# A change to a kernel

A Trainium2 kernel in raw Bass. Each change is traced through the code before it is run; then its result is given, and at the end why.

## The inputs

From the reference program:

~~~python
D_MODEL = 1024
BATCH = 1
SEQ = 512
DEPTH = 1
CHUNK = 64
CONV_WIDTH = 512
CONV_KERNEL = 31
RWKV_WIDTH = 512
RWKV_HEAD = 64
RWKV_HEADS = RWKV_WIDTH // RWKV_HEAD
LORA_W = 64
LORA_A = 64
LORA_G = 128
N_EXPERTS = 64
TOP_K = 8
N_GROUPS = 8
TOPK_GROUPS = 4
D_EXPERT = 256
D_SHARED = 256
ROUTED_SCALE = 2.5
EXPERT_BLOCK = 256
RMS_EPS = 1e-6
LN_EPS = 1e-5
GN_EPS = 64e-5
COL_CONV = 2 * CONV_WIDTH
COL_RWKV = 3 * RWKV_WIDTH + LORA_W + LORA_A + LORA_G
COL_GATE = 2 * D_MODEL
D_IN = COL_CONV + COL_RWKV + COL_GATE
kernel_name = 'hybrid_conv_rwkv7_moe_stream_encoder'
_drawn_inputs = setup_inputs
def setup_inputs(seed: int = 0) -> dict:
    key = jax.random.key(seed)
    keys = jax.random.split(key, 40)
    counter = [0]
    def nk():
        k = keys[counter[0]]
        counter[0] += 1
        return k
    def nrm(shape, scale):
        return jax.random.normal(nk(), shape, jnp.float32) * scale
    def gain(shape):
        return 1.0 + nrm(shape, 0.05)
    L, D, CW, RW = DEPTH, D_MODEL, CONV_WIDTH, RWKV_WIDTH
    return {
        'x': nrm((BATCH, SEQ, D), 1.0),
        'c': nrm((BATCH, D), 1.0),
        'w_ada': nrm((L, D, 6 * D), 0.5 * D ** -0.5),
        'b_ada': nrm((L, 6 * D), 0.02),
        'norm_mix_pre': gain((L, D)),
        'norm_mix_post': gain((L, D)),
        'norm_ffn_pre': gain((L, D)),
        'norm_ffn_post': gain((L, D)),
        'w_in': nrm((L, D, D_IN), D ** -0.5),
        'mu_shift': jax.random.uniform(nk(), (L, COL_RWKV), jnp.float32),
        'conv_w': nrm((L, CONV_KERNEL, CW), CONV_KERNEL ** -0.5),
        'conv_b': nrm((L, CW), 0.02),
        'conv_ln_g': gain((L, CW)),
        'conv_ln_b': nrm((L, CW), 0.02),
        'p_conv': nrm((L, CW, D), CW ** -0.5),
        'w0': nrm((L, RW), 1.0) - 1.5,
        'w2': nrm((L, LORA_W, RW), LORA_W ** -0.5),
        'a0': nrm((L, RW), 0.5),
        'a2': nrm((L, LORA_A, RW), 0.5 * LORA_A ** -0.5),
        'g2': nrm((L, LORA_G, RW), LORA_G ** -0.5),
        'k_k': 0.85 + nrm((L, RW), 0.05),
        'k_a': gain((L, RW)),
        'r_k': nrm((L, RWKV_HEADS, RWKV_HEAD), 0.1),
        'gn_g': gain((L, RW)),
        'gn_b': nrm((L, RW), 0.02),
        'p_rwkv': nrm((L, RW, D), RW ** -0.5),
        'w_o': nrm((L, D, D), D ** -0.5),
        'w_router': nrm((L, D, N_EXPERTS), D ** -0.5),
        'b_router': nrm((L, N_EXPERTS), 0.01),
        'we_gate': nrm((L, N_EXPERTS, D, D_EXPERT), D ** -0.5),
        'we_up': nrm((L, N_EXPERTS, D, D_EXPERT), D ** -0.5),
        'we_down': nrm((L, N_EXPERTS, D_EXPERT, D), D_EXPERT ** -0.5),
        'ws_gate': nrm((L, D, D_SHARED), D ** -0.5),
        'ws_up': nrm((L, D, D_SHARED), D ** -0.5),
        'ws_down': nrm((L, D_SHARED, D), D_SHARED ** -0.5),
    }
def setup_inputs(seed=0):
    import zlib
    import numpy as np
    out = dict(_drawn_inputs(seed))
    spreads = {}
    factors = {'norm_ffn_post': 4.123, 'conv_b': 2.874, 'conv_ln_b': 3.646, 'k_k': 3.247, 'gn_b': 5.184}
    for name, (base, spread) in spreads.items():
        noise = np.random.default_rng([zlib.crc32(name.encode()), seed]).standard_normal(out[name].shape)
        drawn = base * np.exp(spread * noise) if base else spread * noise
        out[name] = __import__('jax').numpy.asarray(drawn.astype(out[name].dtype))
    for name, factor in factors.items():
        out[name] = (out[name] * factor).astype(out[name].dtype)
    return out
~~~

## The kernel

This version passes the check below. Parts that the changes do not touch are left out, as marked.

~~~python
from contextlib import ExitStack
import concourse.bass as bass
from concourse import mybir
F32 = mybir.dt.float32
F32R = mybir.dt.float32r
BF16 = mybir.dt.bfloat16
I32 = mybir.dt.int32
U32 = mybir.dt.uint32
ALU = mybir.AluOpType
ACT = mybir.ActivationFunctionType
AX = mybir.AxisListType
P = 128
D = 1024
S = 512
KD = D // P
# ... lines 16 to 26 left out
DE = 256
# ... lines 28 to 50 left out
    def sem(self, name):
        self.semaphores.append(self.nc.alloc_semaphore(name=name))
        return self.semaphores[-1]
# ... lines 54 to 84 left out
PAIR = 2 * P
FIRST = 4
DIRECT = 2
# ... lines 88 to 96 left out
def project(nc, w, keep, mix):
    with ExitStack() as stack:
# ... lines 99 to 107 left out
        w_hi = m.sb("w_hi", [P, 2, KD, PAIR], F32R)
# ... lines 109 to 158 left out
        def exact(ap):
            return ap.bitcast(F32)
# ... lines 161 to 186 left out
        def _(pool):
# ... lines 188 to 196 left out
            for b in range(len(Z_TILES) // 2):
                pool.wait_ge(s_whi, b + 1)
                pool.tensor_tensor(pair(ring_lo, b), pair(ring, b), exact(w_hi[:, b % 2, :, :]), ALU.subtract).then_inc(s_wlo, 1)
        @block.scalar
        def _(act):
# ... lines 202 to 229 left out
            def split(b):
# ... lines 231 to 233 left out
                act.activation(w_hi[:, b % 2, :, :], pair(ring, b), ACT.Copy).then_inc(s_whi, 1)
# ... lines 235 to 263 left out
        def _(pe):
# ... lines 265 to 323 left out
            for n, (s, t) in enumerate(Z_TILES):
# ... lines 325 to 334 left out
                for k in range(KD):
# ... lines 336 to 338 left out
                    for i, (weights, h) in enumerate(((w_hi[:, n // 2 % 2, k, cs], h_hi), (w_hi[:, n // 2 % 2, k, cs], h_lo),
# ... lines 340 to 348 left out
        def _(dve):
# ... lines 350 to 356 left out
            def ada_partial(i):
# ... lines 358 to 361 left out
                first = DIRECT if i < FIRST else 0
                for k in range(first, KD):
                    c_k = keep.silu_c[:, k:k + 1]
                    if k == first:
                        last = nc.vector.tensor_scalar(acc[:, i % 2, :], ring[:, slot, k, :], c_k, None, ALU.mult)
                    else:
                        last = nc.vector.scalar_tensor_tensor(out=acc[:, i % 2, :], in0=ring[:, slot, k, :], scalar=c_k,
# ... lines 369 to 397 left out
            for k in range(KD):
# ... lines 399 to 402 left out
                nc.vector.tensor_tensor(h_lo[:, k, :], hT[:, k, :], exact(h_hi[:, k, :]), ALU.subtract).then_inc(s_hlo, 1)
            def conv_taps(first, end):
                for product in range(first, end):
# ... lines 406 to 436 left out
def rwkv(nc, w, keep, mix):
    with ExitStack() as stack:
# ... lines 439 to 950 left out
        def _(dve):
# ... lines 952 to 965 left out
            for r in range(RT_):
                link.wait(done[r])
                chunks = cum[:, r, :].rearrange("p (c t) -> p c t", c=NT)
                done[r] = link.sign(V.tensor_tensor(chunks, chunks, wide(mid[:, r, :].unsqueeze(2), [P, NT, P]), ALU.subtract))
            for r in range(RT_):
                link.wait(done[r])
                V.tensor_tensor(sg[:, r, :], cum[:, r, :], sg[:, r, :], ALU.subtract).then_inc(s_cc, 1)
# ... lines 973 to 1090 left out
            def conv_centre(r):
                V.tensor_tensor(co[:, r, :], co[:, r, :], conv_stat[:, :], ALU.subtract).then_inc(s_cd, 1)
# ... lines 1093 to 1321 left out
def route(nc, w, keep, moe):
    with ExitStack() as stack:
# ... lines 1324 to 1353 left out
        colf, before = m.sb("colf4", [P, P]), m.sb("before", [P, P])
# ... lines 1355 to 1369 left out
        def _(sp):
# ... lines 1371 to 1377 left out
            for b in range(moe.RING):
# ... lines 1379 to 1417 left out
        def _(pe):
# ... lines 1419 to 1458 left out
            def places():
# ... lines 1460 to 1473 left out
            places()
# ... lines 1475 to 1482 left out
        def _(dve):
            link = Link(dve, s_v)
            V = nc.vector
            def hidden(t):
# ... lines 1487 to 1506 left out
            hidden(0)
# ... lines 1508 to 1515 left out
            hidden(1)
# ... lines 1517 to 1539 left out
            hidden(2)
# ... lines 1541 to 1546 left out
            link(V.tensor_tensor(rank[:, :, :], rank[:, :, :], sel[:, :, :], ALU.subtract))
# ... lines 1548 to 1551 left out
            for j in range(3):
                link(V.tensor_copy(parts[:, :, :, j], whole))
                if j < 2:
                    link(V.tensor_tensor(whole, whole, parts[:, :, :, j], ALU.subtract))
            hidden(3)
            dve.wait_ge(s_pos, 1)
            link(V.tensor_scalar(left[:, :, :], sel[:, :, :], -1.0, 4.0 * S, ALU.add, ALU.mult))
            link.sign(V.tensor_tensor(moe.place[:, :, :], left[:, :, :],
                                      bank[0][:, 0:NT * NE].rearrange("p (t e) -> p t e", t=NT), ALU.add))
            link(V.tensor_copy(cnt[:, :], bank[1][:, 0:NE]))
            link(V.tensor_scalar(more[:, :], cnt[:, :], float(P), None, ALU.is_gt))
            for j in range(2, NT):
                link(V.tensor_scalar(part[:, :], cnt[:, :], float(j * P), None, ALU.is_gt))
                link(V.tensor_tensor(more[:, :], more[:, :], part[:, :], ALU.add))
            link(V.tensor_tensor_scan(ends[:, :], keep.ones[:, 0:NE], more[:, :], float(NE), ALU.mult, ALU.add))
            link(V.tensor_copy(moe.n_blocks[0:1, :], ends[0:1, NE - 1:NE]))
            link(V.tensor_scalar(done_[:, :], ends[:, :], pf[:, 0:1], None, ALU.is_le))
            link(V.tensor_tensor(part[:, :], done_[:, :], more[:, :], ALU.mult))
            link(V.tensor_reduce(bf[:, 2:3], done_[:, :], AX.X, ALU.add))
            link(V.tensor_reduce(bf[:, 3:4], part[:, :], AX.X, ALU.add))
            link(V.tensor_scalar(bf[:, 3:4], bf[:, 3:4], -1.0, pf[:, 0:1], ALU.mult, ALU.add))
            link(V.tensor_scalar(bf[:, 3:4], bf[:, 3:4], float(1 - NE), float(P), ALU.add, ALU.mult))
            link(V.tensor_scalar(bf[:, 2:3], bf[:, 2:3], float(NE - 1), None, ALU.min))
            link(V.tensor_scalar(part[:, 0:1], pf[:, :], float(NE), None, ALU.is_lt))
            link(V.tensor_scalar(bf[:, 3:4], bf[:, 3:4], 0.0, float(S - P), ALU.max, ALU.min))
            link(V.tensor_scalar(part[:, 1:2], part[:, 0:1], -1.0, 1.0, ALU.mult, ALU.add))
            link(V.tensor_tensor(bf[:, 1:2], bf[:, 3:4], part[:, 1:2], ALU.mult))
            link(V.tensor_tensor(bf[:, 2:3], bf[:, 2:3], part[:, 1:2], ALU.mult))
            link(V.tensor_tensor(part[:, 2:3], pf[:, :], part[:, 0:1], ALU.mult))
            V.tensor_tensor(bf[:, 0:1], bf[:, 2:3], part[:, 2:3], ALU.add).then_inc(s_blk, 1)
            dve.wait_ge(s_blkp, 1)
            link(V.tensor_copy(moe.blocks[0:1, :, :].rearrange("p a b -> p (a b)"), bank[2][0:1, 0:2 * P]))
def plan_experts(nc, m, w, keep, moe):
    moe.RING = 4
    with ExitStack() as first_use:
        raw = Memory(nc, first_use)
        gate_up = [moe.x1] + [raw.sb(f"gate_up{i}", [P, NT, D]) for i in range(1, moe.RING)]
    low = [moe.low0] + [m.sb(f"gate_up_low{i}", [P, 2, KD, DE], F32R) for i in range(1, moe.RING)]
    moe.gate_up = [t[:, :, :].rearrange("p a d -> p (a d)").rearrange("p (j k n) -> p j k n", j=2, k=KD) for t in gate_up]
    moe.low = low
    moe.down = m.sb("down_ring", [P, moe.RING, 2, D])
    moe.place = m.sb("place", [P, NT, NE])
    moe.parts = m.sb("table_parts", [P, NT, NE, 3, 3], BF16)
    moe.iota = m.sb("iota", [P, S])
    moe.xg = m.sb("xg", [P, 4, D])
    moe.blocks = m.sb("blocks", [1, 2, P], I32)
    moe.n_blocks = m.sb("n_blocks", [1, 1], I32)
    moe.offsets = m.sb("offsets", [P, 2])
    moe.s_gate_up = [m.sem(f"expert_gate_up{i}_in") for i in range(moe.RING)]
    moe.s_down = [m.sem(f"expert_down{i}_in") for i in range(moe.RING)]
    moe.rows = nc.dram_tensor("expert_rows", (S * TOPK, D), F32, kind="Internal").ap()
    halves = [w["we_gate"][0].rearrange("e (p k) n -> e p k n", k=KD), w["we_up"][0].rearrange("e (p k) n -> e p k n", k=KD)]
    last = w["we_down"][0].rearrange("e (p k) n -> e p k n", k=2)
    def of(part, expert):
        return part[expert] if isinstance(expert, int) else part[bass.ds(expert, 1)].rearrange("a p k n -> (a p) k n")
    def load_gate_up(engine, expert, slot):
        for j, part in enumerate(halves):
            engine.dma_start(moe.gate_up[slot][:, j, :, :], of(part, expert)).then_inc(moe.s_gate_up[slot], 16)
    def load_down(engine, expert, slot):
        engine.dma_start(moe.down[:, slot, :, :], of(last, expert)).then_inc(moe.s_down[slot], 16)
    moe.load_gate_up, moe.load_down = load_gate_up, load_down
def experts(nc, w, keep, moe):
    with ExitStack() as stack:
        m = Memory(nc, stack)
        RING = moe.RING
        hot = m.sb("hot", [P, 2, NT, P], BF16)
        column = m.sb("column", [P, 2, NT, 9], BF16)
        number = m.sb("number", [P, 4, 3])
        tokens = m.sb("tokens", [P, 4, 1], U32)
        row_ids = m.sb("row_ids", [P, 4, 1], U32)
        x_hi, x_lo = m.sb("x_hi", [P, 2, KD, P], F32R), m.sb("x_lo", [P, 2, KD, P], F32R)
        w_hi = m.sb("gate_up_high", [P, 2, 2, KD, DE], F32R)
        sig = m.sb("sig5", [P, 2, DE])
        hid = m.sb("hid", [P, 2, DE])
        hT = m.sb("hT5", [P, 2, 2, P])
        y = m.sb("y5", [P, 2, D])
        carrier = m.sb("carrier", [1, 2])
        px = [m.bank(f"px{i}") for i in range(2)]
        pgu = [m.bank(f"p_gate_up{i}") for i in range(2)]
        py = [m.bank(f"py{i}") for i in range(2)]
        ph, pid = m.bank("ph"), m.bank("pid")
        s_gather, s_scatter = m.sem("p5_gather_may_start"), m.sem("p5_scatter_may_start")
        s_hot = m.sem("p5_one_hot")
        s_hi, s_lo, s_loP = m.sem("p5_weights_high"), m.sem("p5_weights_low"), m.sem("p5_weights_low_by_pool")
        s_id = m.sem("p5_numbers_product")
        s_sum = m.sem("p5_numbers_whole")
        s_num, s_rows = m.sem("p5_token_numbers"), m.sem("p5_row_numbers")
        s_xg = [m.sem(f"p5_gathered{i}") for i in range(4)]
        s_x = m.sem("p5_x_turned")
        s_xhi, s_xlo = m.sem("p5_x_high"), m.sem("p5_x_low")
        s_gu = m.sem("p5_gate_up")
        s_sig, s_t, s_hid = m.sem("p5_sigmoid"), m.sem("p5_silu"), m.sem("p5_hidden")
        s_h, s_hA = m.sem("p5_hidden_turned"), m.sem("p5_hiddenT")
        s_y, s_yA, s_yV = m.sem("p5_down"), m.sem("p5_y_by_scalar"), m.sem("p5_y_by_vector")
        s_x1 = m.sem("p5_x1_in")
        s_out = [m.sem(f"p5_scattered{i}") for i in range(2)]
# ... lines 1648 to 1654 stand in the diff
            return slice(i * KD // PIECES, (i + 1) * KD // PIECES)
        def steps(engine, stages, last=None):
            most = max(lead for lead, _ in stages)
            for i in range(-most, 4):
                for lead, code in stages:
                    if i + lead >= 0 and (i >= 0 or i + lead < lead):
                        code(i + lead, i + lead, True)
            with engine.Fori(1, MAIN // 4) as turn:
                for u in range(4):
                    for lead, code in stages:
                        code(4 * turn + (u + lead), u + lead, True)
            count = engine.value_load(moe.n_blocks[0:1, 0:1], min_val=NE, max_val=MAXB)
            with engine.Fori(MAIN // 4, STEPS // 4) as turn:
                with engine.If(4 * turn < count):
                    for u in range(4):
                        for lead, code in stages:
                            with engine.If(4 * turn + (u + lead) < count):
                                code(4 * turn + (u + lead), u + lead, False)
                                if last is not None and lead == 0:
                                    last(4 * turn + u, u)
        def split_of(engine, semaphore, b, i):
            engine.wait_ge(semaphore, PIECES * b + (i + 1))
        def taken(engine, semaphore, b, back):
            if isinstance(b, int) and b < back:
                return
            engine.wait_ge(semaphore, b - back + 1)
        def slot_done(engine, semaphores, b, u, per):
            if isinstance(b, int):
                engine.wait_ge(semaphores[b % 4], per * (b // 4 + 1))
            else:
                engine.wait_ge(semaphores[u % 4], per // 4 * b + (per - per // 4 * (u % 4)))
        def scattered(engine, b, u):
            if isinstance(b, int):
                engine.wait_ge(s_out[b % 2], 16 * (b // 2 + 1))
            else:
                engine.wait_ge(s_out[u % 2], 8 * b + (16 - 8 * (u % 2)))
        def left(engine, b, u):
            if isinstance(b, int) and b < 2:
                return
            scattered(engine, b - 2, u % 2)
        @block.sync
        def _(sp):
            with sp.Fori(1, NE // RING) as turn:
                for u in range(RING):
                    sp.wait_ge(s_gu, RING * turn + (u - RING + 1))
                    moe.load_gate_up(sp, RING * turn + u, u)
                    sp.wait_ge(s_y, RING * turn + (u - RING + 1))
                    moe.load_down(sp, RING * turn + u, u)
            count = sp.value_load(moe.n_blocks[0:1, 0:1], min_val=NE, max_val=MAXB)
            with sp.Fori(NE // RING, STEPS // RING) as turn:
                with sp.If(RING * turn < count):
                    for u in range(RING):
                        with sp.If(RING * turn + u < count):
                            expert = sp.value_load(moe.blocks[0:1, 0, bass.ds(RING * turn + u, 1)], min_val=0, max_val=NE - 1)
                            sp.wait_ge(s_gu, RING * turn + (u - RING + 1))
                            moe.load_gate_up(sp, expert, u)
                            sp.wait_ge(s_y, RING * turn + (u - RING + 1))
                            moe.load_down(sp, expert, u)
            sp.wait_ge(s_y, count)
            sp.dma_start(moe.x1[:, :, :], keep.x1_dram.rearrange("(t p) d -> p t d", p=P)).then_inc(s_x1, 16)
            sp.wait_ge(s_x1, 16)
        @block.gpsimd
        def _(pool):
            last_token, last_row = pool.to_reg(S - 1), pool.to_reg(S * TOPK - 1)
            def carry_wait(semaphore, b, place):
                taken(pool, semaphore, b, 1)
                nc.gpsimd.tensor_tensor(carrier[0:1, place:place + 1], moe.offsets[0:1, 0:1], moe.offsets[0:1, 0:1],
                                        ALU.add).then_inc(semaphore, 1)
            def gather(b, u, first):
                pool.wait_ge(s_num, b + 1)
                taken(pool, s_x, b, 4)
                carry_wait(s_gather, b, 0)
                pool.indirect_dma_start(moe.xg[:, u % 4, :], None, keep.h2_dram,
                                        bass.IndirectOffsetOnAxis(tokens[:, u % 4, 0:1], 0),
                                        bounds_check=last_token, oob_is_err=False).then_inc(s_xg[u % 4], 16)
            def scatter(b, u, first):
                pool.wait_ge(s_rows, b + 1)
                pool.wait_ge(s_yA, b + 1)
                pool.wait_ge(s_yV, b + 1)
                carry_wait(s_scatter, b, 1)
                pool.indirect_dma_start(moe.rows, bass.IndirectOffsetOnAxis(row_ids[:, u % 4, 0:1], 0), y[:, u % 2, :], None,
                                        bounds_check=last_row, oob_is_err=False).then_inc(s_out[u % 2], 16)
            def low_last(b, u, first):
                for i in range(PIECES - BY_POOL, PIECES):
                    split_of(pool, s_hi, b, i)
                    pool.tensor_tensor(moe.low[u % RING][:, :, piece(i), :], moe.gate_up[u % RING][:, :, piece(i), :],
                                       exact(w_hi[:, u % 2, :, piece(i), :]), ALU.subtract).then_inc(s_loP, 1)
            steps(pool, [(2, low_last), (4, gather), (0, scatter)], lambda b, u: scattered(pool, b, u))
        @block.scalar
        def _(act):
            def high(i):
                def code(b, u, first):
                    if i == 0:
                        slot_done(act, moe.s_gate_up, b, u, 32)
                        taken(act, s_gu, b, 2)
                    act.activation(w_hi[:, u % 2, :, piece(i), :], moe.gate_up[u % RING][:, :, piece(i), :], ACT.Copy).then_inc(s_hi, 1)
                return code
            def sigmoid(b, u, first):
                act.wait_ge(s_gu, b + 1)
                taken(act, s_hid, b, 2)
                act.activation(sig[:, u % 2, :], pgu[u % 2][:, 0:DE], ACT.Sigmoid).then_inc(s_sig, 1)
            def x_high(b, u, first):
                act.wait_ge(s_x, b + 1)
                taken(act, s_gu, b, 2)
                for half in range(2):
                    act.activation(x_hi[:, u % 2, 4 * half:4 * half + 4, :], px[half][:, :].rearrange("p (k s) -> p k s", k=4),
                                   ACT.Copy).then_inc(s_xhi, 1)
            def hiddenT(b, u, first):
                act.wait_ge(s_h, b + 1)
                taken(act, s_y, b, 2)
                act.activation(hT[:, u % 2, :, :], ph[:, 0:2 * P].rearrange("p (k s) -> p k s", k=2), ACT.Copy).then_inc(s_hA, 1)
            def y_half(b, u, first):
                act.wait_ge(s_y, b + 1)
                left(act, b, u)
                act.activation(y[:, u % 2, 0:N], py[0][:, :], ACT.Copy).then_inc(s_yA, 1)
            steps(act, [(2, high(0)), (2, high(1)), (0, hiddenT), (2, high(2)), (2, high(3)), (1, sigmoid), (2, x_high), (0, y_half)])
        @block.tensor
        def _(pe):
            def gate_up(part):
                def code(b, u, first):
                    if part == 0:
                        pe.wait_ge(s_xlo, 2 * b + 2)
                        taken(pe, s_hid, b, 2)
                    for i in range(part * PIECES // 2, (part + 1) * PIECES // 2):
                        split_of(pe, s_hi, b, i)
                        if i < PIECES - BY_POOL:
                            pe.wait_ge(s_lo, (PIECES - BY_POOL) * b + (i + 1))
                        else:
                            pe.wait_ge(s_loP, BY_POOL * b + (i + 1 - PIECES + BY_POOL))
                        for k in range(i * KD // PIECES, (i + 1) * KD // PIECES):
                            for n, (x, weights) in enumerate(((x_hi, w_hi[:, u % 2, :, k, :]), (x_lo, w_hi[:, u % 2, :, k, :]),
                                                              (x_hi, moe.low[u % RING][:, :, k, :]))):
                                mm = pe.matmul(pgu[u % 2][:, :], x[:, u % 2, k, :], weights, start=(k == 0 and n == 0),
                                               stop=(k == KD - 1 and n == 2))
                    if part == 1:
                        mm.then_inc(s_gu, 1)
                return code
            def turn_x(b, u, first):
                slot_done(pe, s_xg, b, u, 16)
                if not (isinstance(b, int) and b == 0):
                    pe.wait_ge(s_xlo, 2 * b)
                rows = moe.xg[:, u % 4, :].rearrange("p (d k) -> p k d", k=KD)
                for k in range(KD):
                    mm = pe.transpose(px[k // 4][:, (k % 4) * P:(k % 4 + 1) * P], rows[:, k, :], keep.ident[:, :])
                mm.then_inc(s_x, 1)
            def turn_hidden(b, u, first):
                pe.wait_ge(s_hid, b + 1)
                taken(pe, s_hA, b, 1)
                rows = hid[:, u % 2, :].rearrange("p (d k) -> p k d", k=2)
                for k in range(2):
                    mm = pe.transpose(ph[:, k * P:(k + 1) * P], rows[:, k, :], keep.ident[:, :])
                mm.then_inc(s_h, 1)
            def numbers(b, u, first):
                pe.wait_ge(s_hot, b + 1)
                taken(pe, s_num, b, 1)
                for t in range(NT):
                    mm = pe.matmul(pid[:, 0:9], hot[:, u % 2, t, :], column[:, u % 2, t, :], start=(t == 0), stop=(t == NT - 1))
                mm.then_inc(s_id, 1)
            def down(b, u, first):
                pe.wait_ge(s_hA, b + 1)
                taken(pe, s_yA, b, 1)
                taken(pe, s_yV, b, 1)
                slot_done(pe, moe.s_down, b, u, 16)
                weights = moe.down[:, u % RING, :, :]
                for half in range(2):
                    for k in range(2):
                        mm = pe.matmul(py[half][:, :], hT[:, u % 2, k, :], weights[:, k, half * N:half * N + N],
                                       start=(k == 0), stop=(k == 1))
                mm.then_inc(s_y, 1)
            steps(pe, [(1, gate_up(0)), (0, turn_hidden), (1, gate_up(1)), (2, turn_x), (4, numbers), (0, down)])
        @block.vector
        def _(dve):
            V = nc.vector
            def silu(b, u, first):
                dve.wait_ge(s_sig, b + 1)
                V.scalar_tensor_tensor(out=sig[:, u % 2, :], in0=pgu[u % 2][:, 0:DE], scalar=number[:, u % 4, 0:1], in1=sig[:, u % 2, :],
                                       op0=ALU.mult, op1=ALU.mult).then_inc(s_t, 1)
            def hidden(b, u, first):
                dve.wait_ge(s_gu, b + 1)
                dve.wait_ge(s_t, b + 1)
                taken(dve, s_h, b, 2)
                V.tensor_tensor(hid[:, u % 2, :], sig[:, u % 2, :], pgu[u % 2][:, DE:2 * DE], ALU.mult).then_inc(s_hid, 1)
            def low(i):
                def code(b, u, first):
                    split_of(dve, s_hi, b, i)
                    V.tensor_tensor(moe.low[u % RING][:, :, piece(i), :], moe.gate_up[u % RING][:, :, piece(i), :],
                                    exact(w_hi[:, u % 2, :, piece(i), :]), ALU.subtract).then_inc(s_lo, 1)
                return code
            def x_low(b, u, first):
                for half in range(2):
                    dve.wait_ge(s_xhi, 2 * b + (half + 1))
                    ks = slice(4 * half, 4 * half + 4)
                    V.tensor_tensor(x_lo[:, u % 2, ks, :], px[half][:, :].rearrange("p (k s) -> p k s", k=4),
                                    exact(x_hi[:, u % 2, ks, :]), ALU.subtract).then_inc(s_xlo, 1)
            def numbers(b, u, first):
                dve.wait_ge(s_id, b + 1)
                taken(dve, s_x, b, 4)
                V.tensor_reduce(number[:, u % 4, :], pid[:, 0:9].rearrange("p (v j) -> p v j", j=3), AX.X, ALU.add).then_inc(s_sum, 1)
                dve.wait_ge(s_sum, b + 1)
                V.tensor_tensor(tokens[:, u % 4, :], number[:, u % 4, 1:2], moe.offsets[:, 0:1], ALU.add).then_inc(s_num, 1)
            def row_numbers(b, u, first):
                dve.wait_ge(s_num, b + 1)
                left(dve, b, u)
                V.tensor_tensor(row_ids[:, u % 4, :], number[:, u % 4, 2:3], moe.offsets[:, 1:2], ALU.add).then_inc(s_rows, 1)
            def places(b, u, first):
                expert, start = b, 0
                if not first:
                    expert = dve.value_load(moe.blocks[0:1, 0, bass.ds(b, 1)], min_val=0, max_val=NE - 1)
                    start = dve.value_load(moe.blocks[0:1, 1, bass.ds(b, 1)], min_val=0, max_val=S - P)
                taken(dve, s_id, b, 2)
                V.tensor_copy(column[:, u % 2, :, :].unsqueeze(2),
                              moe.parts[:, :, bass.ds(expert, 1), :, :].rearrange("p t e v j -> p t e (v j)"))
                V.tensor_tensor(hot[:, u % 2, :, :], moe.iota[:, bass.ds(start, P)].unsqueeze(1).to_broadcast([P, NT, P]),
                                moe.place[:, :, bass.ds(expert, 1)].to_broadcast([P, NT, P]), ALU.is_equal).then_inc(s_hot, 1)
            def y_half(b, u, first):
                dve.wait_ge(s_y, b + 1)
                left(dve, b, u)
                V.tensor_copy(y[:, u % 2, N:2 * N], py[1][:, :]).then_inc(s_yV, 1)
            steps(dve, [(2, low(0)), (2, low(1)), (4, places), (2, low(2)), (1, silu), (1, hidden), (2, x_low), (4, numbers),
                        (1, row_numbers), (0, y_half)])
def combine(nc, w, keep, moe, out):
    with ExitStack() as stack:
        m = Memory(nc, stack)
        H = TOPK // 2
        rows = m.sb("rows6", [P, NT, TOPK, D])
        x1 = moe.x1
        y, scaled = m.sb("y6", [P, NT, D]), m.sb("scaled6", [P, NT, D])
        sq = m.sb("sq6", [P, 2, N])
        first, second = m.sb("first_half6", [P, NT, 2]), m.sb("second_half6", [P, NT])
        whole, rstd = m.sb("whole6", [P, NT]), m.sb("rstd6", [P, NT])
        bank = [m.bank(f"e{i}") for i in range(2 * NT)]
        s_pe_in = [m.sem(f"p6_tensor_rows{t}_in") for t in range(NT + 1)]
        s_dve_in = [m.sem(f"p6_vector_rows{t}_in") for t in range(NT + 1)]
        s_sum = m.sem("p6_tensor_sum")
        s_pair, s_tree = m.sem("p6_pairs"), m.sem("p6_tree")
        s_y, s_gt = m.sem("p6_y"), m.sem("p6_y_gated")
        s_half, s_whole, s_r = m.sem("p6_half_squares"), m.sem("p6_squares"), m.sem("p6_rstd")
        s_o, s_st = m.sem("p6_out"), m.sem("p6_stored")
        s_a = m.sem("p6_scalar_chain")
        block = stack.enter_context(nc.Block())
        expert_rows = moe.rows.rearrange("(t p j) d -> t p j d", p=P, j=TOPK)
        LAST = NT - 1
        def cols(half):
            return slice(half * N, half * N + N)
        @block.sync
        def _(sp):
            for t in range(LAST):
                sp.dma_start(rows[:, t, 0:H, :], expert_rows[t][:, 0:H, :]).then_inc(s_pe_in[t], 16)
                sp.dma_start(rows[:, t, H:TOPK, :], expert_rows[t][:, H:TOPK, :]).then_inc(s_dve_in[t], 16)
            for half in range(2):
                sp.dma_start(rows[:, LAST, 0:H, cols(half)], expert_rows[LAST][:, 0:H, cols(half)]).then_inc(s_pe_in[LAST + half], 16)
                sp.dma_start(rows[:, LAST, H:TOPK, cols(half)],
                             expert_rows[LAST][:, H:TOPK, cols(half)]).then_inc(s_dve_in[LAST + half], 16)
            for t in range(NT):
                for half in range(2):
                    sp.wait_ge(s_o, 2 * t + half + 1)
                    sp.dma_start(out[0, t * P:(t + 1) * P, cols(half)], x1[:, t, cols(half)]).then_inc(s_st, 16)
            sp.wait_ge(s_st, 16 * 2 * NT)
        @block.tensor
        def _(pe):
            for t in range(NT):
                for half in range(2):
                    pe.matmul(bank[2 * t + half][:, :], keep.ident[:, :], moe.shared[:, t, cols(half)], start=True, stop=False)
                    pe.wait_ge(s_pe_in[t + half if t == LAST else t], 16)
                    for j in range(H):
                        mm = pe.matmul(bank[2 * t + half][:, :], keep.ident[:, :], rows[:, t, j, cols(half)],
                                       start=False, stop=(j == H - 1))
                    mm.then_inc(s_sum, 1)
        @block.gpsimd
        def _(pool):
            for t in range(NT):
                pool.wait_ge(s_whole, t + 1)
                pool.tensor_tensor(rstd[:, t:t + 1], whole[:, t:t + 1], keep.power[:, 0:1], ALU.pow).then_inc(s_r, 1)
        @block.scalar
        def _(act):
            link = Link(act, s_a)
            for t in range(NT):
                act.wait_ge(s_y, 2 * t + 1)
                if t:
                    link.wait()
                act.activation(sq[:, 0, :], y[:, t, cols(0)], ACT.Square, accum_out=first[:, t, 0:1]).then_inc(s_half, 1)
                act.wait_ge(s_half, t + 1)
                link.sign(act.activation(first[:, t, 1:2], first[:, t, 0:1], ACT.Copy, bias=D * RMS_EPS))
                act.wait_ge(s_y, 2 * t + 2)
                link(act.activation(sq[:, 1, :], y[:, t, cols(1)], ACT.Square, accum_out=second[:, t:t + 1]))
                act.activation(whole[:, t:t + 1], second[:, t:t + 1], ACT.Identity, bias=first[:, t, 1:2]).then_inc(s_whole, 1)
        @block.vector
        def _(dve):
            V = nc.vector
            gt = keep.gate2
            trees = [0, 0]
            def tree(t, cs):
                V.tensor_tensor(rows[:, t, H:H + 2, cs], rows[:, t, H:H + 2, cs], rows[:, t, H + 2:TOPK, cs],
                                ALU.add).then_inc(s_pair, 1)
                trees[0] += 1
                dve.wait_ge(s_pair, trees[0])
                V.tensor_tensor(rows[:, t, H, cs], rows[:, t, H, cs], rows[:, t, H + 1, cs], ALU.add).then_inc(s_tree, 1)
                trees[1] += 1
            def add(t, half):
                dve.wait_ge(s_tree, trees[1])
                dve.wait_ge(s_sum, 2 * t + half + 1)
                V.tensor_tensor(y[:, t, cols(half)], rows[:, t, H, cols(half)], bank[2 * t + half][:, :], ALU.add).then_inc(s_y, 1)
# ... lines 1957 to 2009 left out
        moe = Names()
        moe.shared = m.sb("shared", [P, NT, D])
        with ExitStack() as first_use:
            moe.x1 = Memory(nc, first_use).sb("x1_again", [P, NT, D])
        moe.low0 = m.sb("gate_up_low0", [P, 2, KD, DE], F32R)
# ... lines 2015 to 2038 left out
~~~

## The check

Each version is built for the chip and then run in the instruction-level simulator with its race detector on. The run must end, and the outputs must be finite and agree with the reference within bounds. A version can fail by a data race, a semaphore race, a deadlock, NaN or inf, wrong values, a read of memory that it has not written, or a refusal by the build. The simulator fills memory that was never written with NaN and refuses most reads of bytes that still belong to an earlier tile.

## Change 1, to the kernel above

~~~diff
--- before.py
+++ after.py
@@ -1648,7 +1648,7 @@
         block = stack.enter_context(nc.Block())
         MAIN = NE - 4
         STEPS = (MAXB + 3) // 4 * 4
-        PIECES, BY_POOL = 4, 1
+        PIECES, BY_POOL = 4, 0
         def exact(ap):
             return ap.bitcast(F32)
         def piece(i):
~~~

### Trace

1. The single hunk changes `BY_POOL` from 1 to 0 and leaves `PIECES` at 4. It touches the range in `low_last` on GpSimd, the choice between `s_lo` and `s_loP` in `gate_up` on TensorE with its thresholds, the buffers `moe.low`, `w_hi` and `moe.gate_up`, and the count that `low(i)` on VectorE adds to `s_lo`.

2. GpSimd. `for i in range(PIECES - BY_POOL, PIECES)` was `range(3, 4)` and becomes `range(4, 4)`, which is empty. Removed with it, per block b: the wait `split_of(pool, s_hi, b, 3)`, that is `s_hi >= 4b + 4`; the subtract that writes `moe.low[u % RING][:, :, 6:8, :]` (`piece(3)` is `slice(6, 8)` with KD = 8); and the increment of `s_loP`. So `s_loP` stays 0. Does anything still wait on it? The only printed wait is in the `else` of `if i < PIECES - BY_POOL`. The test is now `i < 4`, true for i = 0 to 3, so that branch is never traced.

3. Does another engine take over piece 3? The VectorE stage list is `[(2, low(0)), (2, low(1)), (4, places), (2, low(2)), (1, silu), ...]`. It names `low(0)`, `low(1)` and `low(2)` only and does not depend on `BY_POOL`. Each call ends in one `.then_inc(s_lo, 1)`, so `s_lo` gains 3 per block, and in this phase k = 6 and 7 of `moe.low` get no writer.

4. TensorE thresholds. `pe.wait_ge(s_lo, (PIECES - BY_POOL) * b + (i + 1))` was 3b + i + 1 for i = 0 to 2, matching the producer. It is now 4b + i + 1 for i = 0 to 3: block 0 asks for 1, 2, 3, 4; block 1 for 5 to 8; block 2 for 9 to 12; block 30 for up to 124 against 93 made through that block; block 63 for 256. `s_lo` reaches 3(n + 1) after VectorE finishes block n. Value 4 therefore comes from `low(0)` of block 1, values 5 and 6 from its other two pieces, and value 7 from `low(0)` of block 2.

5. How far can the producer run ahead? `low(i)` waits by `split_of(dve, s_hi, b, i)` for `s_hi >= 4b + i + 1`. On ScalarE `high(0)` calls `taken(act, s_gu, b, 2)`: no wait on `s_gu` for b = 0 and 1, and `s_gu >= b - 1` after that. Blocks 0 and 1 are free, block 2 needs `s_gu >= 1`, block 3 needs `s_gu >= 2`. `s_gu` rises once per block, at the end of `gate_up(1)`.

6. Order of the prologue in `steps`: a stage with lead L runs at trip i for b = i + L when that is not negative. VectorE, trip -2: low(0..2) of block 0, places(2), x_low(0), numbers(2). Trip -1: low(0), low(1) of block 1, places(3), low(2), silu(0), hidden(0), x_low(1), numbers(3), row_numbers(0). TensorE, trip -2: turn_x(0), numbers(2). Trip -1: gate_up(0) and gate_up(1) of block 0, turn_x(1), numbers(3). Can `s_lo >= 4` be met for block 0? `low(0)` of block 1 needs `s_hi >= 5`, from `high(0)` of block 1 at ScalarE trip -1, after x_high(0), which needs only turn_x(0). No step there needs `s_gu`, so the wait passes.

7. TensorE then runs i = 3 of block 0: k = 6 and 7, n = 2 reads `moe.low[0][:, :, k, :]`. Slot 0 is `moe.low0`, declared `m.sb("gate_up_low0", [P, 2, KD, DE], F32R)` in the outer scope. No printed line writes k = 6, 7 of it. Whether `route` uses `moe.low0` earlier, for instance for the shared expert, lies in left-out lines. It is allocated apart from slots 1 to 3, before `plan_experts`. If unwritten, the matmul reads never-written bytes (refused, or NaN into `pgu[0]`); if written earlier, it adds stale finite values and the run goes on.

8. Following on: `s_gu` = 1, so `high` of block 2 and `low(0..2)` of block 2 can run. Block 1 on TensorE, trip 0: part 0 needs `s_lo` 5 and 6, already made. Part 1 needs 7 and 8, from `low(0)` and `low(1)` at the head of VectorE trip 0, which need `s_hi` 9 and 10 from the head of ScalarE trip 0. The earlier waits (silu(0), hidden(0), x_low(1), numbers(3), row_numbers(0), y stages not yet due) are met by block 0, turn_x(1) and numbers(3). So i = 3 of block 1 runs and reads `moe.low[1][:, :, 6:8, :]`. That is `gate_up_low1`, fresh from `m.sb` in `plan_experts`, whose only writer for those k was the removed subtract.

9. The drift ends the run later. After block 1 `s_gu` = 2. Block 2 part 0 (trip 1) needs 9, then 10, which is `low(0)` of block 3: `high(0)` needs `s_gu >= 2`, met. Part 1 needs 11, then 12, which is `low(2)` of block 3, needing `high(2)` after hiddenT(1); turn_hidden(1) precedes part 1, so it is met. Block 3 needs 13 to 16. Value 16 is `low(0)` of block 5, needing `s_gu >= 4`, which only the end of block 3 gives. That cycle is a certain deadlock, at block 3.

10. Races: the new thresholds are at least the old ones, so pieces 0 to 2 stay ordered after their `low` writes. `w_hi` piece 3 is still guarded by `split_of(pe, s_hi, b, i)`.

11. Ranking. The reads of unwritten k = 6, 7 come on every schedule, at block 0 if `moe.low0` is untouched and at block 1 in any case, both before the deadlock at block 3. NaN from them would only follow the read. The forecast is a stop at the unwritten read, with the hang as the outcome if the simulator lets that read pass.

Verdict before the run: it reads memory that it has not written, or goes out of bounds (chance of passing: 1 in 100).

### Result

The version read memory that it had not written, or went out of bounds.

~~~text
RuntimeError: Attempt to read data for sbuf tensor gate_up_low0 (id: 68) accessed memory that's potentially conflicting with
  - x1_again (line 48, 
~~~

## Trying a fix

Steps 3 and 7 found it: no engine writes piece 3, k = 6 and 7. TensorE reads them in `gate_up_low0` (id 68), whose bytes there still belong to `x1_again` (line 48; the message is cut after that). VectorE's stage list must supply `low(3)`, for every slot.

~~~diff
--- before.py
+++ after.py
@@ -1871,5 +1871,5 @@
                 left(dve, b, u)
                 V.tensor_copy(y[:, u % 2, N:2 * N], py[1][:, :]).then_inc(s_yV, 1)
-            steps(dve, [(2, low(0)), (2, low(1)), (4, places), (2, low(2)), (1, silu), (1, hidden), (2, x_low), (4, numbers),
+            steps(dve, [(2, low(0)), (2, low(1)), (4, places), (2, low(2)), (2, low(3)), (1, silu), (1, hidden), (2, x_low), (4, numbers),
                         (1, row_numbers), (0, y_half)])
 def combine(nc, w, keep, moe, out):
~~~

`low(3)` writes k = 6 and 7 and lifts `s_lo` to four per block, matching TensorE's `4b + i + 1`, so the deadlock of step 9 goes too. Its wait is met by `high(3)`, which stands before `sigmoid` on ScalarE, so no cycle arises. `s_gu` still protects the reuse of `w_hi` and the slots. A small risk stays in the guarded tail, where VectorE gains one `If` and GpSimd keeps an empty one. Chance of passing: 93 in 100.

The patched version passed the check.

The run confirms that `low(3)` gives every piece a writer and meets TensorE's counts; the patched version was not run on a chip. The patch cures the fault and keeps GpSimd free of the subtract. `low_last`, `s_loP` and the `else` branch stay as dead code, which could be removed.

## Why change 1 failed

The rule is that, for most reads, bytes of an overlaid buffer may be read under the new tile's name only if they were last written under it. `moe.x1` is released with `first_use` before `moe.low0` is allocated, and both take 16,384 bytes per partition, so they likely overlay exactly: each subtract rewrites one piece in place. Before the change `low_last`, ordered by `s_loP`, did this for k = 6, 7.

By the code a chip would be harmed too (not run): it would likely add whole weights where the small remainder belongs, then hang at block 3.

The trace in hindsight. Steps 3, 6 and 7 decided it: a piece has no writer, and the wait for it passes through block 1's increment. The counts in steps 4 and 9 hold. Step 6 misorders VectorE trip -2, where `places(2)` runs between `low(1)` and `low(2)`; this does not change its conclusion. Step 1 is false where it lists the count that `low(i)` adds to `s_lo` among what the hunk touches: as step 3 has it, that count stays three per block.

Step 7 is false in "reads never-written bytes (refused, or NaN into `pgu[0]`)": `moe.gate_up[0]` views `moe.x1`, so the bytes were written under that tile's name and hold finite weights. The word "refused" in it came true, for the other reason that the bytes still belong to an earlier tile. Step 11 repeats it in "NaN from them". Step 8 makes the same slip in calling `gate_up_low1` "fresh": it is allocated after `first_use` releases `gate_up1` to `gate_up3`, so its bytes likely belong to `gate_up1` and hold expert 1's weights.

Step 7 left open what `route` does with `moe.low0`. The refusal does not settle that; it shows that the bytes read at slot 0 still belonged to `x1_again`. Step 7's other branch, in which an earlier write lets the run go on, likely fails too: expert 0's weights must be loaded after such a write, into the same bytes and under the name of `moe.x1`. The read in step 8 was not needed. The deadlock of step 9 was not reached in the failing run, and the patched version lacks it.

To carry over. When a constant that divides pieces of work between engines is changed, check that every piece still has a writer in the hand-written stage lists, and that the increments per block equal the multiplier in the consumer's wait. Where a buffer may take the bytes of a released one, check under which name its bytes were last written.
